# A change to a kernel

A Trainium2 kernel in raw Bass. Each change is traced through the code before it is run; then its result is given, and at the end why.

## The inputs

From the reference program:

~~~python
D_MODEL = 2048
BATCH = 1
SEQ = 256
DEPTH = 1
D_CONV = D_MODEL // 2
CONV_WIDTH = 3
N_HEADS = 16
N_KV_HEADS = 4
HEAD_DIM = 64
D_ATTN = N_HEADS * HEAD_DIM
D_KV = N_KV_HEADS * HEAD_DIM
WINDOW = 128
BLOCK = 128
ROPE_THETA = 10000.0
N_BRANCH = 2
D_FF = 5632
EPS = 1e-6
SPLIT_SIZES = (D_CONV, D_CONV, D_CONV, D_ATTN, D_KV, D_KV, D_MODEL, D_MODEL)
SPLIT_POINTS = tuple(int(p) for p in np.cumsum(SPLIT_SIZES)[:-1])
D_IN_PROJ = int(sum(SPLIT_SIZES))
D_MIX = D_MODEL
CONV_CH = D_MIX // 2
N_Q_HEADS = (D_MIX - CONV_CH) // HEAD_DIM
N_KV_HEADS_2 = 2
GQA_GROUP = N_Q_HEADS // N_KV_HEADS_2
ATTN_CH = N_Q_HEADS * HEAD_DIM
KV_CH = N_KV_HEADS_2 * HEAD_DIM
IN_COLS = 2 * CONV_CH + ATTN_CH + 2 * KV_CH
CONV_K = 31
ROT_DIM = HEAD_DIM // 4
ROPE_THETA_2 = 500000.0
N_KEYS = 128
N_EXPERTS = N_KEYS * N_KEYS
PEER_HEADS = 8
PEER_KEY_DIM = 256
PEER_HALF = PEER_KEY_DIM // 2
PEER_TOPK = 16
PEER_CHUNK = 128
_drawn_inputs = setup_inputs
def setup_inputs(seed=0):
    out = dict(first_inputs(seed))
    for name, value in second_inputs(seed + 1).items():
        if name != "x":
            out[name + "_2"] = value
    return out
def setup_inputs(seed=0):
    import zlib
    import numpy as np
    out = dict(_drawn_inputs(seed))
    spreads = {}
    factors = {'b_gate': 4.656,
     'sink_logits': 8.0,
     'norm1_g_2': 2.89,
     'conv_ln_g_2': 13.504,
     'conv_ln_b_2': 13.058,
     'q_norm_g_2': 7.602,
     'k_norm_g_2': 8.0,
     'attn_sinks_2': 164.902,
     'conv_dw_b_2': 6.001,
     'norm2_g_2': 5.788}
    for name, (base, spread) in spreads.items():
        noise = np.random.default_rng([zlib.crc32(name.encode()), seed]).standard_normal(out[name].shape)
        drawn = base * np.exp(spread * noise) if base else spread * noise
        out[name] = __import__('jax').numpy.asarray(drawn.astype(out[name].dtype))
    for name, factor in factors.items():
        out[name] = (out[name] * factor).astype(out[name].dtype)
    return out
~~~

## The kernel

This version passes the check below. Parts that the changes do not touch are left out, as marked.

~~~python
from contextlib import ExitStack
import numpy as np
import concourse.bass as bass
from concourse import mybir
F32 = mybir.dt.float32
F32R = mybir.dt.float32r
BF16 = mybir.dt.bfloat16
I32 = mybir.dt.int32
U32 = mybir.dt.uint32
ALU = mybir.AluOpType
ACT = mybir.ActivationFunctionType
AX = mybir.AxisListType
D = 2048
S = 256
# ... lines 15 to 18 left out
CONSTS = {}
PARAMS = {}
def _columns(table, sizes):
    at = 0
    for name, n in sizes:
        table[name] = (at, n)
        at += n
    return at
# ... lines 27 to 30 left out
def constants():
    c = np.zeros((128, N_CONST), np.float32)
    def put(name, a):
        at, n = CONSTS[name]
        c[:, at:at + n] = np.asarray(a, np.float32).reshape(128, n)
# ... lines 36 to 80 left out
def _program(nc, a, out, ctx):
    def sem(name):
        return ctx.enter_context(nc.semaphore(name))
    PE, DV, AC, PO, SP = [Engine(sem("s_" + n)) for n in ("pe", "dve", "act", "pool", "sp")]
    base = [16640]
    def at(name, shape, dt=F32, offset=None):
# ... lines 87 to 93 left out
    CONST = at("CONST", [128, N_CONST])
    PAR = at("PAR", [128, N_PARAM])
    SINK = at("SINK", [128, 2, 16])
    QKG = at("QKG", [128, 2, 64])
    SM = at("SM", [128, 256])
    ROT = at("ROT", [128, 12, 16])
    POSI = at("POSI", [128, 2], I32)
    RES = at("RES", [128, 2, D])
    UN = at("UN", [128, 2, D])
    gb_at = base[0]
    GB = at("GB", [128, D])
    RAW = at("RAW", [128, NRAW, 1024])
    HI = at("HI", [128, NHI, 1024], F32R)
    LO = at("LO", [128, NHI, 1024], F32R)
    XX = at("XX", [128, 16, 2, S], F32R)
    XH, XL = XX[:, :, 0, :], XX[:, :, 1, :]
    STAGE = at("STAGE", [128, 16, S], offset=base[0])
    FH = at("FH", [128, 16, S], F32R)
    UF = at("UF", [128, 16, S], offset=base[0])
    FL = at("FL", [128, 16, S], F32R)
    arena = base[0]
    def over(name, shape, where, dt=F32):
        return at(name, shape, dt, offset=arena + where)
# ... lines 117 to 150 left out
    OH2 = at("OH2", [128, 2, 4, 128, 2], BF16, offset=gb_at)
    TG = at("TG", [128, 128, 3, 2], BF16, offset=gb_at + 4 * K)
    TR = at("TR", [128, 2, S], offset=gb_at + 6 * K)
    mask1_at = const_at + 4 * CONSTS["mask1"][0]
    BP = at("BP", [128, 2, S], offset=const_at + 4 * CONSTS["mask2"][0])
    TAB = at("TAB", [128, 2, S], BF16, offset=mask1_at)
    KEYS2 = at("KEYS2", [128, 128, 2], BF16, offset=mask1_at + K)
# ... lines 158 to 240 left out
    background = []
    beside = []
# ... lines 243 to 252 left out
    def step():
        advance(evacuations)
        advance(beside)
        owed[0] += rate[0]
        while owed[0] >= 1:
            owed[0] -= 1
            advance(background)
    def pause(n):
        for _ in range(n):
            yield
# ... lines 263 to 274 left out
    def flush():
        settle()
        while background or beside:
            advance(background)
            advance(beside)
# ... lines 280 to 364 left out
    def spare_two():
        t_next[0] += t_next[0] % 2
        (i, _, fr), (i2, _, fr2) = spare(), spare()
        assert i % 2 == 0 and i2 == i + 1
        return i, PS[:, 2048 + 512 * i:3072 + 512 * i], [fr, fr2]
# ... lines 370 to 388 left out
    def scale_of_both(m, box):
        ss, v, y1, y2, y = (SM[:, 232 + at:232 + at + n] for at, n in ((0, 4), (4, 2), (6, 2), (8, 2), (10, 2)))
# ... lines 391 to 411 left out
    def normed(scale_and_mark, gb, m_g, free, m_id=None):
# ... lines 413 to 418 left out
        for q in range(4):
# ... lines 420 to 422 left out
            for t in range(2):
                i, b, fr = spare()
# ... lines 425 to 429 left out
                m = PE.do(fn, m_un[q, t], fr, m_id or m_const)
# ... lines 431 to 439 left out
    def turned(g, gb, m_in, m_g, free, marks, m_un, m_un_read):
# ... lines 441 to 446 left out
        for t in range(2):
            i, b, fr = spare()
# ... lines 449 to 453 left out
            m = PE.do(fn, m_u[t], fr)
# ... lines 455 to 460 left out
    def spread(y, m_y, diag, r, *free):
        md = [AC.do(lambda e, t=t: e.activation(diag[:, t, :], ident, ACT.Copy, scale=y[:, t:t + 1]), m_y, *free)
              for t in range(2)]
        i, b, fr = spare()
# ... lines 465 to 469 left out
        m = PE.do(fn, md, fr)
# ... lines 471 to 478 left out
    def attention(nkv, q_tok, k_tok, v_tok, qt_, kt_, sc, pt, mask, sink, at0, m_in, res_box, seen):
        per = 8 // nkv
        m_q, m_k = [], []
        for t in range(2):
            for g in range(2):
                i, b, fr = spare()
# ... lines 485 to 489 left out
                m = PE.do(fn, fr, m_in)
# ... lines 491 to 495 left out
            i, b, fr = spare()
# ... lines 497 to 500 left out
            m_turn = PE.do(fn, fr, m_in)
# ... lines 502 to 507 left out
        stats = [[SM[:, at + 16 * j:at + 16 * j + 16] for j in range(5)] for at in (32, 112)]
# ... lines 509 to 513 left out
        def score(qt, g):
# ... lines 515 to 517 left out
            for r in range(2):
                i, b, fr = spare()
# ... lines 520 to 527 left out
                m = PE.do(fn, fr, m_q, m_k)
# ... lines 529 to 556 left out
        def turn_over(qt, g):
            got = []
            for kb in range(seen[qt]):
                i, b, fr = spare()
# ... lines 561 to 564 left out
                turned[g] = m = PE.do(fn, fr, m_div[g])
# ... lines 566 to 573 left out
        def values(qt, half):
            i, b, fr = spare()
# ... lines 576 to 585 left out
            pt_read[half] = m = PE.do(fn, fr, m_t[2 * half], m_t[2 * half + 1])
            h, l = (z[:, at0 + 4 * half:at0 + 4 * half + 4, 128 * qt:128 * qt + 128] for z in (FH, FL))
            t_free[i] = sp = split(h, l, b.rearrange("p (k s) -> p k s", k=4), m, res_box.get("dst_free"))
# ... lines 589 to 635 left out
        before = m_rope[-1] if m_rope else None
# ... lines 637 to 655 left out
        m_rope.append(DV.do(lambda e, t=t: e.tensor_copy(k_tok[:, t, :, 64:128], k_tok[:, t, :, 0:64]), w))
# ... lines 657 to 661 left out
    background.append(attention(4, q_tok, k_tok, V1, QT, KT, sc1, pt1, const("mask1"), SINK[:, 0, :], 0,
# ... lines 663 to 782 left out
    beside.append(scale_spread())
# ... lines 784 to 819 left out
        yield
        m = DV.do(lambda e: e.tensor_scalar(rot[2], rot[0], float(np.pi / 2), None, ALU.add), m)
        m = DV.do(lambda e: e.tensor_scalar(rot[3], rot[2], float(np.pi), None, ALU.is_gt), m)
        m = DV.do(lambda e: e.scalar_tensor_tensor(out=rot[2], in0=rot[3], scalar=-TWO_PI, in1=rot[2],
                                                   op0=ALU.mult, op1=ALU.add), m)
        yield
        PI_ = 3.1415925
        m1 = DV.do(lambda e: e.tensor_scalar(rot[0], rot[0], PI_, -PI_, ALU.min, ALU.max), m)
        m2 = DV.do(lambda e: e.tensor_scalar(rot[2], rot[2], PI_, -PI_, ALU.min, ALU.max), m)
        m_sin = AC.do(lambda e: e.activation(rot[4], rot[0], ACT.Sin), m1)
        m_cos = AC.do(lambda e: e.activation(rot[5], rot[2], ACT.Sin), m2)
    background.append(rotations())
    ff_free = [mix_ready, mix_ready]
    zf_free = [mix_ready, mix_ready]
    sum_free[id(BF)] = [mix_ready, m_sq]
    m_down = m_mix_read
    n_ff = 0
    for n, th in enumerate(thirds):
        act_ready = []
        for q in th:
            av, gv = AV[n_ff % 2], GV[n_ff % 2]
            silu = []
            def first(m, av=av, silu=silu):
                silu.append(AC.do(lambda e: e.activation(av[:], av[:], ACT.Silu), m))
            def second(m, av=av, gv=gv, silu=silu, j=4 * (q - th[0]), i=n_ff % 2, act_ready=act_ready, m_down=m_down):
                m = DV.do(lambda e: e.tensor_tensor(gv[:], gv[:], av[:], ALU.mult), m, silu[0])
                ff_free[i] = split(FH[:, j:j + 4, :], FL[:, j:j + 4, :], gv[:], m, m_down)
                act_ready.append(ff_free[i])
            for i, (dst, c0, then) in enumerate(((av, 4 * q, first), (gv, 44 + 4 * q, second))):
                z, marks = ZF[i], []
                ms = [product_both(x_ready, z[:, 2 * b:2 * b + 2, :], BF, lambda i=i: zf_free[i]) for b in range(2)]
                zf_free[i] = marks
                evacuations.append(centred(dst, z, c0, ms, ff_free[n_ff % 2], marks, then))
            n_ff += 1
        if n == 2:
            m_res_read, m_x_read = m_un, mm_done[-1]
            x_marks, m_un, m_un_read = [None] * 4, [], []
        for g in range(4):
            pair, banks, m = product(True, 4 * len(th), FH, FL, lambda k: act_ready[k // 4])
            if n == 2:
                acc_free[pair] = residual_both(banks, m, g, m_res_read)
            else:
                acc_free[pair] = residual(banks, m, g, False, m_un)
        if n == 0:
            m_gb1 = DV.do(lambda e: e.tensor_tensor(GB1[:], GB1[:], GB[:], ALU.mult), m_gb, m_gb1)
        m_down = mm_done[-1]
    late.clear()
    advance(evacuations)
    late_ready = lambda k: x_marks[k // 4]
    box, m_res, arena_free = {}, [], [m_un, ff_free, m_junk]
    R2, RD2 = STAGE[:, 8, :], STAGE[:, 9, :].rearrange("p (t s) -> p t s", t=2)
    m_r2 = []
    def scales():
        yield
        yield
        yield from scale_of_both(m_ssq[0], box)
        m_r2.append(spread(*box["both"], RD2, R2, m_down))
        yield
        y1, m_y1 = box["first"]
        for q in range(4):
            for t in range(2):
                m_res.append(scaled(RES, y1, GB, q, t, m_y1, m_gb, m_un))
            yield
    beside.append(scales())
    BI = UF[:].rearrange("p c s -> p (c s)")[:, 0:1280]
    m_bi = PO.dma(lambda e: e.dma_start(BI, rows(a["b_qkv_2"])), l_bi, m_down)
    CV = GB[:].rearrange("p (c s) -> p c s", c=8)
    m_pad = []
    m_cv = [None] * 8
    def causal(cs, m_h, taps):
        n = 0
        for c in cs:
            m_cv[c] = DV.do(lambda e, c=c: e.tensor_scalar(CV[:, c, :], HP[:, c, 0:S], par("cw2", 31 * c),
                                                           par("cb2", c), ALU.mult, ALU.add), m_h, m_pad, m_res)
        yield
        for k in range(1, 31):
            for c in cs:
                m_cv[c] = DV.do(lambda e, c=c, k=k: e.scalar_tensor_tensor(
                    out=CV[:, c, :], in0=HP[:, c, k:k + S], scalar=par("cw2", 31 * c + k), in1=CV[:, c, :],
                    op0=ALU.mult, op1=ALU.add), m_cv[c])
# ... lines 900 to 911 stand in the diff
        for k in ks:
            diagonal(c, k)
            if k % 2:
                yield
    def causal_pe(cs, m_h):
        for c in cs:
# ... lines 918 to 930 stand in the diff
                                                                           ALU.add), m, m_res)
            held.discard(i)
            yield
    def conv_input(p, m_h):
        pair, banks, m = product(False, 16, XH, XL, late_ready)
        if p == 0:
            m_pad.append(DV.do(lambda e: e.memset(HP[:, :, 0:30], 0.0), arena_free))
        r = R2.unsqueeze(1).to_broadcast([128, 2, S])
        sg, hp = (SG[:, (2 * p) % 4:(2 * p) % 4 + 2, :], HP[:, 2 * p:2 * p + 2, 30:286])
        m_g = DV.do(lambda e: e.tensor_tensor(sg, two(banks[1]), r, ALU.mult), m, m_h, m_r2, arena_free)
        m_v = DV.do(lambda e: e.tensor_tensor(hp, two(banks[0]), r, ALU.mult), m)
        acc_free[pair] = [m_g, m_v]
        box2["dst_free"].append(m_v)
        m_sg = [AC.do(lambda e, c=c: e.activation(sg[:, c, :], sg[:, c, :], ACT.Sigmoid,
                                                  bias=par("b2", 8 + 2 * p + c)), m_g) for c in range(2)]
        return [DV.do(lambda e, c=c: e.scalar_tensor_tensor(
            out=hp[:, c, :], in0=hp[:, c, :], scalar=par("b2", 2 * p + c), in1=sg[:, c, :], op0=ALU.add,
            op1=ALU.mult), m_v, m_sg[c]) for c in range(2)]
    box2 = {"dst_free": [m_down]}
    m_h = conv_input(0, None)
# ... lines 951 to 957 stand in the diff
        pair, banks, m = product(True, 16, XH, XL, late_ready, width=w)
        free = []
        for t in range(2):
            d = Z2[:, t, 512 * g:512 * g + w]
            y, m_y = box["both"]
            r = DV.do(lambda e, d=d, g=g, w=w, t=t, y=y, b=banks[t]: e.scalar_tensor_tensor(
                out=d, in0=b[:, 0:w], scalar=y[:, t:t + 1], in1=BI[:, 512 * g:512 * g + w], op0=ALU.mult,
                op1=ALU.add), m, m_y, m_bi, arena_free)
            free.append(r)
# ... lines 967 to 973 stand in the diff
        sq = un[:, 2048 * t:2048 * t + 1152]
        ss, v, y = (SM[:, 112 + 20 * (3 * t + i):112 + 20 * (3 * t + i) + 18] for i in range(3))
        m = AC.do(lambda e: e.activation(sq, Z2[:, t, 0:1152], ACT.Square), z_done[t], m_un_read)
        m_qk.append(AC.do(lambda e: e.activation(V2[:, t, :], Z2[:, t, 1152:1280], ACT.Copy), z_done[t]))
        yield
        m = DV.do(lambda e: e.tensor_reduce(ss, sq.rearrange("p (h d) -> p h d", d=64), AX.X, ALU.add), m)
        yield
        m = rstd(ss, 1.0 / 64, v, y, m)
        yield
        m = DV.do(lambda e: e.tensor_tensor(z, z, y.unsqueeze(2).to_broadcast([128, 18, 64]), ALU.mult), m)
        yield
        m = [DV.do(lambda e, i=i, lo=lo, n=n: e.tensor_tensor(
            z[:, lo:lo + n, :], z[:, lo:lo + n, :], QKG[:, i, :].unsqueeze(1).to_broadcast([128, n, 64]), ALU.mult),
            m, m_small) for i, lo, n in ((0, 0, 16), (1, 16, 2))]
        yield
        r1, r2 = z[:, :, 0:8], z[:, :, 8:16]
        c, s = (w[:, t, :].unsqueeze(1).to_broadcast([128, 18, 8]) for w in (cos2, sin2))
        w4 = [un[:, 2048 * t + 1200 + 144 * i:2048 * t + 1344 + 144 * i].rearrange("p (h d) -> p h d", d=8)
              for i in range(4)]
        ms = [DV.do(lambda e, o=o, r=r, f=f: e.tensor_tensor(o, r, f, ALU.mult), m, m_sin, m_cos)
              for o, r, f in ((w4[0], r1, c), (w4[1], r2, s), (w4[2], r2, c), (w4[3], r1, s))]
        yield
        m1 = DV.do(lambda e: e.tensor_tensor(r1, w4[0], w4[1], ALU.subtract), ms)
        m2 = DV.do(lambda e: e.tensor_tensor(r2, w4[2], w4[3], ALU.add), ms)
        kz = Z2[:, t, 1024:1152].rearrange("p (k d) -> p k d", k=2)
        m3 = [DV.do(lambda e, j=j: e.tensor_copy(KD2[:, t, :, 64 * j:64 * j + 64], kz), m1, m2) for j in range(2)]
        m_qk.extend([m1, m2, m3])
        yield
# ... lines 1002 to 1015 stand in the diff
        advance(on_pe)
    while beside:
        advance(beside)
    box1["pt_read"] = box2["sc_free"]
    un_free.append(box2["sc_free"])
    rate[0] = 1
    conv_ready = []
    def layer_normed():
        nonlocal m_gb, m_keys
        i, b, fr = spare()
        held.add(i)
        mu = b[:, 0:S]
        HV = HP[:].rearrange("p c s -> p (c s)")[:, 0:2048].rearrange("p (c s) -> p c s", c=8)
        def summed(o, src, c, m):
            return PE.do(lambda e: e.matmul(o, const("mean"), src[:, c, :], start=c == 0, stop=c == 7,
                                            skip_group_check=True), m)
        for c in range(8):
            m = summed(mu, CV, c, [fr, m_cv[c]])
            if c == 3:
                yield
        yield
        i2, b, fr = spare()
        held.add(i2)
        var = b[:, 0:S]
        quarters, m_sq = [], []
        for q in range(4):
            c2 = slice(2 * q, 2 * q + 2)
            quarters.append(DV.do(lambda e, c2=c2: e.tensor_tensor(
                CV[:, c2, :], CV[:, c2, :], mu.unsqueeze(1).to_broadcast([128, 2, S]), ALU.subtract), m))
            m_sq.append(AC.do(lambda e, c2=c2: e.activation(HV[:, c2, :], CV[:, c2, :], ACT.Square), quarters[q],
                              m_cv))
            if q % 2:
                yield
        t_free[i] = quarters
        held.discard(i)
        for q in range(4):
            for c in (2 * q, 2 * q + 1):
                m = summed(var, HV, c, [fr, m_sq[q]])
            if q == 1:
                yield
        yield
        vv, yy = SG[:, 0, :], SG[:, 1, :]
        t_free[i2] = m = DV.do(lambda e: e.tensor_copy(SG[:, 2, :], var), m)
        held.discard(i2)
        m_yy = rstd(SG[:, 2, :], 1.0, vv, yy, m)
        yield
        for half in range(2):
            c4 = slice(4 * half, 4 * half + 4)
            m = DV.do(lambda e, c4=c4: e.tensor_tensor(CV[:, c4, :], CV[:, c4, :], yy.unsqueeze(1).to_broadcast(
                [128, 4, S]), ALU.mult), m_yy)
            ms = [AC.do(lambda e, c=c: e.activation(HV[:, c, :], CV[:, c, :], ACT.Silu, bias=par("lnb", c),
                                                    scale=par("lng", c)), m)
                  for c in range(4 * half, 4 * half + 4)]
            yield
            conv_ready.append(split(FH[:, 4 * half:4 * half + 4, :], FL[:, 4 * half:4 * half + 4, :],
                                    HV[:, 4 * half:4 * half + 4, :], ms, m_down, dg_read, m_bi_read))
            yield
        m_gb = PO.dma(lambda e: e.dma_start(GB[:], rows(a["norms"][4])), l_gb2, ms)
        m_keys = PO.dma(lambda e: e.dma_start(KEYT[:], a["keys"]), l_keys, box2["pt_read"], ms)
    m_keys = None
    background.append(layer_normed())
    for g in range(4):
        pair, banks, m = product(True, 8, FH, FL, lambda k: [box2[0], box2[1]], k0=8)
        acc_free[pair] = residual(banks, m, g, False, m_res)
    flush()
    for g in range(4):
        pair, banks, m = product(True, 8, FH, FL, lambda k: conv_ready[k // 4])
        acc_free[pair] = residual(banks, m, g, True, m_res)
    x_ready, m_un, m_un_read = normed(scale_of(4, m_ssq[0]), GB, m_gb, m_x_read)
    NEG = -3.0e38
    chosen = [None, None]
    def best(v, idx, s, m):
        m = DV.do(lambda e: e.max(v[:, 0:8], s), m)
        ma = DV.do(lambda e: e.max_index(idx[:, 0:8], v[:, 0:8], s), m)
        m = DV.do(lambda e: e.match_replace(s, v[:, 0:8], s, NEG), m, ma)
        m = DV.do(lambda e: e.max(v[:, 8:16], s), m)
        return DV.do(lambda e: e.max_index(idx[:, 8:16], v[:, 8:16], s), m, ma)
    last_choice = [None]
    def choose(t, g):
        T = TK[:, t, :]
# ... lines 1096 to 1100 left out
        which, sm = W[:, 288:304].bitcast(BF16), W[:, 352:354]
# ... lines 1102 to 1104 left out
        before = last_choice[0]
# ... lines 1106 to 1153 left out
    def against_keys(g, qh, m_qh):
        for t in range(2):
            i, b, fr = spare()
# ... lines 1157 to 1161 left out
            m = PE.do(fn, fr, m_qh, m_keys)
            qh_free[g % 2] = m
            d = SUB[:, t, 4 * g:4 * g + 4, :]
            t_free[i] = AC.do(lambda e, b=b, d=d: e.activation(d, b.rearrange("p (k s) -> p k s", k=4), ACT.Copy), m,
                              conv_ready, box2["pt_read"], box2[1])
# ... lines 1167 to 1170 left out
    for g in range(4):
        pair, banks, m = product(False, 16, XH, XL, x_ready)
        qh = QH[g % 2]
        acc_free[pair] = m_qh = [AC.do(lambda e, i=i, qh=qh, b=banks[i]: e.activation(
            qh[:, 2 * i:2 * i + 2, :], two(b), ACT.Copy), m, qh_free[g % 2], box2["pt_read"], conv_ready)
            for i in range(2)]
        evacuations.append(against_keys(g, qh, m_qh))
        background.extend(choose(t, g) for t in range(2))
    m_tab = []
    def tables():
        turned = []
        for t in range(2):
            i, b, fr = spare()
# ... lines 1184 to 1187 left out
            turned.append((i, b, PE.do(fn, fr, chosen)))
# ... lines 1189 to 1213 left out
    def gates(r, spread):
        marks = []
        built = [None, None]
        def build(blk):
            k, ts, qs = blk % 2, slice(8 * blk, 8 * blk + 8), slice(4 * blk, 4 * blk + 4)
            def pairs(i, n):
                return TAB[:, i, ts].rearrange("p (q j) -> p q j", j=2).unsqueeze(2).to_broadcast([128, 4, n, 2])
            m_oh = DV.do(lambda e: e.tensor_tensor(
                OH2[:, k], KEYS2[:].unsqueeze(1).to_broadcast([128, 4, 128, 2]), pairs(1, 128), ALU.is_equal),
                m_tab, oh_read[k])
            m = DV.do(lambda e: e.tensor_tensor(
                EQ[:, k], KEYS2[:, 32 * r:32 * r + 32, :].unsqueeze(1).to_broadcast([128, 4, 32, 2]), pairs(0, 32),
                ALU.is_equal), m_tab, oh_read[k])
            built[k] = [m_oh, DV.do(lambda e: e.tensor_tensor(
                GOH[:, k], EQ[:, k].unsqueeze(2).to_broadcast([128, 4, 3, 32, 2]),
                TG[:, qs].unsqueeze(3).to_broadcast([128, 4, 3, 32, 2]), ALU.mult), m)]
        def accumulated(k, b, fr):
# ... lines 1231 to 1237 left out
            return PE.do(fn, built[k], fr)
        def side_by_side(k, b, fr):
# ... lines 1240 to 1245 left out
            return PE.do(fn, built[k], fr)
        apart = r > 1
        build(0)
        yield
        for blk in range(32):
            k = blk % 2
            if blk < 31:
                build(blk + 1)
            for _ in range(spread if blk % 4 else max(spread - 1, 1)):
                yield
            if apart:
                i, b, fr = spare_two()
                m_pe = oh_read[k] = side_by_side(k, b, fr)
# ... lines 1259 to 1266 left out
            if k == 0:
                i, b, fr = spare()
            m_pe = oh_read[k] = accumulated(k, b, fr if k == 0 else None)
# ... lines 1270 to 1314 left out
    def first_gates():
        nonlocal hb_free
        gm_read[1] = list(chosen)
        yield from pause(3)
# ... lines 1319 to 1324 left out
    def first_blocks():
        nonlocal hb_free
        for j in range(4):
# ... lines 1328 to 1331 left out
            m_moved[j] = AC.do(lambda e, j=j: e.activation(blocks(GM[0], j), blocks(UF, j), ACT.Copy), m_first[j],
                               staged[2][j])
            yield
            hb_free = weighted(1, j, [staged[1][j], hb_free], blocks(STAGE, j), HB[:], [m_moved[j]] * 8)
# ... lines 1336 to 1339 left out
    background.extend([first_gates(), first_blocks()])
    up_staged(GM[2], staged[0], m_keys_read)
    up_staged(STAGE[:], staged[1], None)
    up_staged(UF[:], staged[2], None)
# ... lines 1344 to 1360 left out
    background.extend([gates(1, 1), multiply_third()])
# ... lines 1362 to 1364 left out
    for c in range(2, 8):
        if c > 2:
            up(c, free, ready[c])
        if c in (2, 4):
            background.append(gates(c // 2 + 1, 3))
# ... lines 1370 to 1440 left out
~~~

## The check

Each version is built for the chip and then run in the instruction-level simulator with its race detector on. The run must end, and the outputs must be finite and agree with the reference within bounds. A version can fail by a data race, a semaphore race, a deadlock, NaN or inf, wrong values, a read of memory that it has not written, or a refusal by the build. The simulator fills memory that was never written with NaN and refuses most reads of bytes that still belong to an earlier tile.

## Change 1, to the kernel above

~~~diff
--- before.py
+++ after.py
@@ -900,12 +900,14 @@
                 n += 1
                 if n % taps == 0:
                     yield
-    DG = [z[:].rearrange("p c s -> p (c s)")[:, 0:2048].rearrange("p (i j) -> p i j", j=128) for z in (STAGE, UF)]
-    dg_read = [m_down] * 32
+    flat = STAGE[:].rearrange("p c s -> p (c s)")
+    DG = [flat[:, at:at + 128] for at in [*range(0, 2048, 128), *range(3072, 4096, 128)]]
+    dg_read = [m_down] * len(DG)
     diagonals = []
     def diagonal(c, k):
-        n = len(diagonals) % 32
-        d = DG[n // 16][:, n % 16, :]
+        n = len(diagonals)
+        n = n if n < 24 else (n - 24) % 16
+        d = DG[n]
         diagonals.append((d, n, AC.do(lambda e: e.activation(d, ident, ACT.Copy, scale=par("cw2", 31 * c + k)),
                                       dg_read[n])))
     def build(c, ks):
@@ -918,13 +920,15 @@
             i, b, fr = spare()
             held.add(i)
             for k in range(31):
-                at = 31 * (c - cs[0]) + k
-                if at >= 8 and len(diagonals) < 31 * len(cs):
+                at = 31 * cs.index(c) + k
+                if at >= 9 and len(diagonals) < 31 * len(cs):
                     diagonal(cs[len(diagonals) // 31], len(diagonals) % 31)
                 d, n, m = diagonals[at]
                 dg_read[n] = m = PE.do(lambda e, c=c, k=k, d=d, b=b: e.matmul(
                     b[:, 0:S], d, HP[:, c, k:k + S], start=k == 0, stop=k == 30, skip_group_check=True),
-                    m, m_h, m_pad, fr if k == 0 else None)
+                    m, m_h[c // 7], m_pad, fr if k == 0 else None)
+                if n >= 16:
+                    box2["dst_free"].append(m)
                 if k % 4 == 3:
                     yield
             m_cv[c] = t_free[i] = DV.do(lambda e, c=c, b=b: e.tensor_scalar(CV[:, c, :], b[:, 0:S], par("cb2", c), None,
@@ -951,7 +955,7 @@
     beside.append(causal([0, 1], m_h, 3))
     m_h = conv_input(1, m_h)
     beside.append(causal([2, 3], m_h, 3))
-    background.append(build(6, range(16)))
+    background.append(build(4, range(24)))
     z_done = [[], []]
     for g in range(3):
         w = 512 if g < 2 else 256
@@ -967,7 +971,6 @@
             z_done[t].append(r)
         acc_free[pair] = free
     m_bi_read = free
-    dg_read[16:] = [m_bi_read] * 16
     m_qk = []
     def heads_normed(t):
         z = Z2[:, t, 0:1152].rearrange("p (h d) -> p h d", d=64)
@@ -1002,14 +1005,15 @@
     box2["sc_free"] = m_qk
     sc2 = UN[:].rearrange("p t (h k) -> p (t h) k", k=256)
     beside.insert(0, together(heads_normed(0), heads_normed(1)))
-    background.append(build(6, range(16, 31)))
+    background.append(pause(8))
     background.append(attention(2, Z2[:, :, 0:1024], KD2, V2, QT2, KT2, sc2, PT2, const("mask2"), SINK[:, 1, :], 8,
                                 m_qk, box2, (1, 2)))
     m_h = conv_input(2, m_h)
-    beside.append(causal([4, 5], m_h, 4))
+    m_h4 = m_h
     m_h = conv_input(3, m_h)
     m_x_read = mm_done[-1]
-    on_pe = [causal_pe((6, 7), m_h)]
+    beside.append(causal([5, 6], [m_h4, m_h], 4))
+    on_pe = [causal_pe((4, 7), [m_h4, m_h])]
     rate[0] = 2
     while on_pe or 1 not in box2:
         step()
~~~

### Trace

1. The diff, hunk by hunk.
 - Hunk 1: `DG` becomes 24 slots of 128 fp32 in `STAGE`, at 0..1920 (slots 0-15) and 3072..3968 (slots 16-23). `UF` is no longer used. `dg_read` gets 24 entries, and the slot number is n below 24, then (n-24)%16.
 - Hunk 2: `at` uses `cs.index(c)`, the refill threshold goes from 8 to 9, the wait becomes `m_h[c // 7]`, and readers of slots 16-23 go into `box2["dst_free"]`.
 - Hunk 3: the prebuild becomes channel 4, taps 0..23.
 - Hunk 4: `dg_read[16:] = [m_bi_read] * 16` goes.
 - Hunk 5: `build(6, range(16, 31))` becomes `pause(8)`. Vector takes channels 5 and 6, and the tensor engine takes 4 and 7.

2. Slot extents. `STAGE` is placed at `base[0]` just before `FH`, so it is the same memory as `FH`, 4096 elements per partition. Slots 0-15 cover 0..2047, channels 0-7. R2 is channel 8 (2048..2303) and RD2 is channel 9 (2304..2559). Slots 16-23 cover 3072..4095, channels 12-15. The last slice is 3968:4096, inside the tensor. There are 16+8=24 entries, which match the 24 in the index rule. No slot touches R2 or RD2, and no space is added.

3. Does the first write of slots 16-23 overtake the last readers of `FH`? Each waits `dg_read[n]`, initially `m_down`, which is `mm_done[-1]` after the last down product. The Trainium skill's TensorE page says matmuls start and complete in program order, so this mark also covers earlier readers of channels 12-15. The `FH` splits of the thirds were themselves awaited by those products. Closed by `dg_read = [m_down] * len(DG)`.

4. Slot reuse. The prebuild makes indices 0..23. At `at`=9 the length is 24, so index 24 goes to slot 0, whose reader was emitted at `at`=0. At `at`=24, index 39 goes to slot 15, read at `at`=15. At `at`=25, index 40 goes to slot 0, where index 24 was read at `at`=24. At `at`=46, index 61 goes to (61-24)%16=5, whose previous occupant, index 45, was read at 45. After that the length is 62 and building stops. Every refill sees the reader's mark because `diagonal` runs before the new matmul and `dg_read[n] = m` was set one tap earlier. With threshold 8, index 39 would be built at `at`=23 and index 40 at 24, before index 24's read; 9 is exactly the needed value.

5. Are the contents right? `cs[len // 31]` gives channel 4 for lengths 24..30, with taps 24..30. Length 31 gives `cs[1]`=7, tap 0, and length 61 gives tap 30. The matmul for c=7 uses at=31+k. `cs` is a tuple, so `index` works: 0 for 4, 1 for 7. The old `c - cs[0]` would have given 3. The prebuild's channel 4 agrees with `cs[0]`. Closed.

6. Is index `at` always built when read? From `at`=9 the list is 15 ahead, and below 9 it needs the prebuild. `build(4, range(24))` yields on odd k, 12 times, and is queued before three products and two `conv_input` calls. The old pair of builds was about 16 advances, with the second queued after those three products. The body of `advance` and the initial rate are left out. The use of `pause(8)` as a separate generator in front of attention only makes sense if the list runs from its head. The new 12-yield build has more room than the old pair had, which also had to be mostly emitted before the first tensor-engine channel.

7. Inputs of the convolution. `conv_input(2)` returns marks for HP channels 4 and 5, kept in `m_h4`; `conv_input(3)` returns those for 6 and 7. 4//7=0 selects `m_h4` and 7//7=1 selects the second. `causal([5, 6], [m_h4, m_h], 4)` waits for both at its first tap, and later taps follow `m_cv[c]`. Nested lists are already accepted in `arena_free = [m_un, ff_free, m_junk]`. The padding is covered by `m_pad` in both paths. Channels 0-3 are unchanged, so all eight are produced once: 0,1 / 2,3 / 5,6 / 4,7.

8. CV writes. CV aliases GB. Vector's first tap and the tensor path's `tensor_scalar` both wait `m_res`. `layer_normed` waits `m_cv[c]` per channel, and `while beside` drains the Vector work before it is queued. Moving channel 4 from one engine to the other leaves no reader on a None mark.

9. The removed `m_bi_read` gate. It protected BI at `UF` 0:1280 from diagonals there. No diagonal now lives in `UF`. The later write over BI is the `FL` channels 0-7 split, which still lists `m_bi_read`. The `FH` half of that split is over slots 0-15 and lists `dg_read`, after both tensor channels are emitted. Closed.

10. Slots 16-23 against attention. `values` writes `FH[:, 8 + 4*half : ...]`, so half 1 covers channels 12-15: columns 0:128 for qt 0 hit even slots and 128:256 for qt 1 hit odd ones. One guard is `res_box.get("dst_free")`, and `box2["dst_free"].append(m)` adds the eight readers. The list is read when the split is emitted. Is the split emitted after tap 23 of channel 4?

11. Count of that. `causal_pe` yields at k=3,7,...: taps 16-19 come in its fifth advance and 20-23 in its sixth. The loop calls `step()` first, with rate 2, so about 12 background advances of attention precede taps 20-23. A `values(0, 1)` emitted within those 12 would not know these readers and would overwrite diagonals: a race.

12. How far attention is by then. The passing code needs `values(0, 0)` to come after `conv_input(3)` is emitted, since that split overwrites R2 in channel 8 and `m_v` of p=3 enters the same list. So at loop entry half 0 of qt 0 is not yet emitted. `pause(8)` yields 8 times against 7 for the old build(16..30), so attention starts no earlier. Before `values(0, 1)` stand the token turns (two t, two g plus one), four score groups with softmax stages, four turn-overs and half 0. The yields of these lie in left-out lines, so the 12 advances cannot be compared exactly. Half 1 needs `m_t[2]` and `m_t[3]`, so all four groups of qt 0 must be through, which favours a late emission.

13. Start of attention against `m_qk`. `heads_normed` has eight yields and sits at the front of `beside`, advanced each step. Attention comes one background advance later than before, so its view of `m_qk` is no poorer. Step 12's delay helps here too.

14. Operand legality. The diagonal is an ACT Copy into fp32 SBUF with a [128,1] scale, and the matmul has fp32 operands and a 256-column output in one bank. The first tap has `start=k == 0` in a held bank. These forms are unchanged, and by the Trainium skill's PSUM page one group in its own bank clears and accumulates correctly.

15. Weighing. Slots, reuse distance, coefficients and input marks all close. The riskiest access is attention's write of `FH` channels 12-15 over slots 16-23, closed only if tap 23 is emitted first. The printed structure makes that likely but not proven. The forecast is a pass, with a data race on those slots as the alternative.

Verdict before the run: it passes the check (chance of passing: 72 in 100).

### Result

The version passed the check. It also gave the right result on a Trainium2 chip.

## Why change 1 passed

A near version failed with a data race:

~~~text
RaceCondition: Single-core race (core 0)
WRITE(STAGE_63) without proper synchronization with prior op READ(STAGE_63) which is PE instruction #9385, but this WRITE is only synchronized with PE instructions through #9360.
Prior Instruction I-26096 :  PE Matmult out=[dt.float32@PS_set+3072:[[4096, 128], [1, 256]]] in=[dt.float32@HP_88_set+1168:[[2288, 128], [1, 256]], dt.float32@STAGE_63_set:[[4096, 128], [1, 128]]] start_tensor_calc=False stop_tensor_calc=False tile_size=(128, 128) tile_position=(0, 0)  update:S[s_pe]++1
[cut]
~~~

From that version to this one:

~~~diff
--- before.py
+++ after.py
@@ -922,5 +922,5 @@
             for k in range(31):
                 at = 31 * cs.index(c) + k
-                if at >= 8 and len(diagonals) < 31 * len(cs):
+                if at >= 9 and len(diagonals) < 31 * len(cs):
                     diagonal(cs[len(diagonals) // 31], len(diagonals) % 31)
                 d, n, m = diagonals[at]
~~~

The tightest place is reuse of slots 0-15 of `DG`. `causal_pe` calls `diagonal` before it emits the matmul of the same `at`, and `diagonal` waits only on the mark then stored in `dg_read[n]`. With 24 diagonals prebuilt, `if at >= 9` makes index `at` + 15: index 40, which takes slot (40-24)%16 = 0, is built at `at` = 25, after the matmul at `at` = 24 has stored its mark for index 24.

With `if at >= 8` the index is `at` + 16, so index 40 is built at `at` = 24. `dg_read[0]` then still holds the mark of tap 0, and the matmul reading index 24 is emitted afterwards. The message fits: `STAGE_63_set` without an offset is slot 0, and `HP_88_set+1168` is 4*286 + 24, channel 4, tap 24. That read is PE #9385, while the write was synchronized only through #9360. The write's own line is cut; it is likely the ACT copy of index 40.

The rule comes from the code: a refill must be emitted after the last reader of its slot's previous contents has stored its mark in `dg_read[n]`. Attention's writes over slots 16-23 rely on the matmuls that read those slots being emitted first; the passing run reported no race there.

The trace in hindsight. The forecast was right. Step 4 decided it and worked out the near version's fault: with threshold 8, index 40 is built "before index 24's read". Its "exactly the needed value" holds only as the smallest safe one; 10 (not run) also keeps the order. Its "was set one tap earlier" is true only from index 40 on: for indices 24 to 39 the reader's mark was set nine taps earlier, which is also safe.

Step 13 is false in "`heads_normed` has eight yields": the printed body has seven. Its "one background advance later" compares 8 yields with 7.

Steps 6, 12 and 13 rested on the left-out body of `advance` and on attention's left-out yields. The pass settles for the simulator that the prebuilt diagonals existed in time and that half 1 came late enough for the list in step 10. The reported chip result was also right.

To carry over. When a ring's size, prebuild or refill threshold changes, compute for each refill which item last held the slot, and check that its reader is emitted before the refill takes its wait mark; a distance equal to the ring size fails if the refill comes before the read in the same trip.
